# A change to a kernel

A Trainium2 kernel in raw Bass. Each change is traced through the code before it is run; then its result is given, and at the end why.

## The inputs

From the reference program:

~~~python
D_MODEL = 1024
BATCH = 1
SEQ = 512
DEPTH = 1
RET_HEADS = 4
RET_DK = 128
RET_DV = 128
RET_WIDTH = RET_HEADS * RET_DV
RET_CHUNK = 128
ROPE_BASE = 10000.0
DIFF_HEADS = 4
DIFF_DK = 64
DIFF_DV = 128
DIFF_WIDTH = DIFF_HEADS * DIFF_DV
Q_BLOCK = 128
MIX_WIDTH = RET_WIDTH + DIFF_WIDTH
COL_SIZES = (RET_HEADS * RET_DK, RET_HEADS * RET_DK, RET_WIDTH, RET_WIDTH,
             DIFF_HEADS * 2 * DIFF_DK, DIFF_HEADS * 2 * DIFF_DK, DIFF_WIDTH)
IN_COLS = sum(COL_SIZES)
COL_SPLITS = tuple(int(s) for s in np.cumsum(COL_SIZES)[:-1])
PEER_HEADS = 8
PEER_N_KEYS = 128
PEER_N_EXPERTS = PEER_N_KEYS * PEER_N_KEYS
PEER_D_QUERY = 256
PEER_D_HALF = PEER_D_QUERY // 2
PEER_TOPK = 16
PEER_TOKEN_CHUNK = 128
DEEPNORM_ALPHA = (2.0 * DEPTH) ** 0.25
DEEPNORM_BETA = (8.0 * DEPTH) ** -0.25
LN_EPS = 1e-5
kernel_name = "hymba_retnet_diffattn_peer_deepnorm"
_drawn_inputs = setup_inputs
def setup_inputs(seed: int = 0) -> dict:
    key = jax.random.key(seed)
    ks = jax.random.split(key, 24)
    nrm = lambda k, shape, s: jax.random.normal(k, shape, jnp.float32) * s
    L = DEPTH
    beta = DEEPNORM_BETA
    col_scale = jnp.concatenate([
        jnp.full((COL_SIZES[0] + COL_SIZES[1],), 1.0),
        jnp.full((COL_SIZES[2],), beta),
        jnp.full((COL_SIZES[3] + COL_SIZES[4] + COL_SIZES[5],), 1.0),
        jnp.full((COL_SIZES[6],), beta),
    ]).astype(jnp.float32)
    w_in = nrm(ks[1], (L, D_MODEL, IN_COLS), D_MODEL ** -0.5) * col_scale
    return {
        "x": nrm(ks[0], (BATCH, SEQ, D_MODEL), 1.0),
        "w_in": w_in,
        "ret_gn_g": 1.0 + nrm(ks[2], (L, RET_WIDTH), 0.02),
        "ret_gn_b": nrm(ks[3], (L, RET_WIDTH), 0.02),
        "diff_lambda_q1": nrm(ks[4], (L, DIFF_DK), 0.1),
        "diff_lambda_k1": nrm(ks[5], (L, DIFF_DK), 0.1),
        "diff_lambda_q2": nrm(ks[6], (L, DIFF_DK), 0.1),
        "diff_lambda_k2": nrm(ks[7], (L, DIFF_DK), 0.1),
        "diff_subln_g": 1.0 + nrm(ks[8], (L, DIFF_WIDTH), 0.02),
        "w_out": nrm(ks[9], (L, MIX_WIDTH, D_MODEL), MIX_WIDTH ** -0.5 * beta),
        "ln1_g": 1.0 + nrm(ks[10], (L, D_MODEL), 0.02),
        "ln1_b": nrm(ks[11], (L, D_MODEL), 0.02),
        "peer_w_query": nrm(ks[12], (L, D_MODEL, PEER_HEADS * PEER_D_QUERY), D_MODEL ** -0.5),
        "peer_sub_keys": nrm(ks[13], (L, PEER_HEADS, 2, PEER_N_KEYS, PEER_D_HALF), PEER_D_HALF ** -0.5),
        "peer_u": nrm(ks[14], (L, PEER_N_EXPERTS, D_MODEL), D_MODEL ** -0.5),
        "peer_v": nrm(ks[15], (L, PEER_N_EXPERTS, D_MODEL), beta),
        "ln2_g": 1.0 + nrm(ks[16], (L, D_MODEL), 0.02),
        "ln2_b": nrm(ks[17], (L, D_MODEL), 0.02),
    }
def setup_inputs(seed=0):
    import zlib
    import numpy as np
    out = dict(_drawn_inputs(seed))
    spreads = {}
    factors = {'ret_gn_g': 3.17, 'ret_gn_b': 3.066, 'diff_subln_g': 2.763, 'ln2_g': 2.856, 'ln2_b': 2.874}
    for name, (base, spread) in spreads.items():
        noise = np.random.default_rng([zlib.crc32(name.encode()), seed]).standard_normal(out[name].shape)
        drawn = base * np.exp(spread * noise) if base else spread * noise
        out[name] = __import__('jax').numpy.asarray(drawn.astype(out[name].dtype))
    for name, factor in factors.items():
        out[name] = (out[name] * factor).astype(out[name].dtype)
    return out
~~~

## The kernel

This version passes the check below. Parts that the changes do not touch are left out, as marked.

~~~python
import concourse.bass as bass
from concourse import mybir
from contextlib import ExitStack
fp32 = mybir.dt.float32
i32 = mybir.dt.int32
u32 = mybir.dt.uint32
ALU = mybir.AluOpType
ACT = mybir.ActivationFunctionType
AX = mybir.AxisListType
P = 128
S = 512
D = 1024
KD = D // P
NB = S // P
H = 4
HW = 512
DK = 64
# ... lines 18 to 20 left out
E = PH * TOPK
ALPHA = 2.0 ** 0.25
LAMBDA_INIT = 0.8 - 0.6
EPS = 1e-5
# ... lines 25 to 30 left out
HALF = 4
# ... lines 32 to 59 left out
RQ, RK, RV, RG, DQ, DKK, DV = range(7)
WIN, WOUT, WQ = 7, 2, 4
PER_WAVE = WIN + WOUT + WQ
ORDER = [[RQ, DQ, DKK, RK, RV, RG, DV], [RQ, RK, RV, RG, DQ, DKK, DV]]
# ... lines 64 to 74 left out
FILLS = proj_fills()
# ... lines 76 to 78 left out
def takes(n, who):
    return sum(f[3] == who for f in FILLS[:n])
# ... lines 81 to 84 left out
def fill_of(w, g):
    return [n for n, f in enumerate(FILLS) if f[:2] == (w, g)][-1]
WEIGH_AT = [None, (2, 1), (3, 1)]
OUT, TURN, ROW = "out", "turn", "row"
BESIDE = {1: [[(ROW, 0)], [(ROW, 1)], [(ROW, 2)], [(ROW, 3)], [(ROW, 4)]],
          2: [[(OUT, 0)], [(OUT, 1)], [(ROW, 5)], [(TURN, 1), (ROW, 6)], [(ROW, 7)]],
          3: [[(OUT, 0)], [(OUT, 1)], [(ROW, 8)], [(TURN, 2), (ROW, 9)], [(ROW, 10)]]}
BEFORE_QUERY = 11
BESIDE_HEAD = {1: 5, 2: 5, 3: 4}
AFTER_NORM = {1: 4, 2: 3, 3: 11}
def tiles_before(b):
    return b * (b + 1) // 2
def ring_slots(p):
    return range(QUAD_AT[p] * HALF, (QUAD_AT[p] + 1) * HALF)
def used(p):
    return QUAD_AT[:p + 1].count(QUAD_AT[p])
def landed(p):
    return 16 * used(p)
def uses_of(quad):
    return QUAD_AT.count(quad)
WEIGH = [(0, 2), (2, 3), (3, 4)]
def weighed_by(j):
    return [n for n, (lo, hi) in enumerate(WEIGH) if lo <= j * HALF // QUARTER < hi][0] + 1
def slot_of(table, e):
# ... lines 109 to 115 stand in the diff
            return ctx.enter_context(nc.sbuf_tensor(name, shape, dt))
        def sem(name):
            return ctx.enter_context(nc.semaphore(name))
        arena = sb("arena", [P, NS * 2 * D])
        fused = [arena[:, i * 2 * D:(i + 1) * 2 * D] for i in SLOTS]
        def part(at, n, pattern=None, **sizes):
            piece = arena[:, at:at + n]
            return piece.rearrange(pattern, **sizes) if pattern else piece
        K = 2 * D
        wide = part(0, K)
        dv = part(K, K, "p (b n) -> p b n", b=NB)
        qT = part(2 * K, 1536, "p (h t) -> p h t", h=H)
        rp = part(2 * K + 1536, 512, "p (c b n) -> p c b n", c=2, b=NB)
# ... lines 129 to 135 stand in the diff
        wt = part(8 * K, 4 * K, "p (i k n) -> p i k n", i=NW, k=KD)
        first_T = part(12 * K, D, "p (k t) -> p k t", k=KD)
        rest_T = part(12 * K + D, 3 * D, "p (k t) -> p k t", k=KD)
        wts = ([wt[:, i, :, :] for i in range(NW)]
               + [part((14 + 2 * i) * K, 2 * K, "p (k n) -> p k n", k=KD) for i in range(NW0 - NW)])
# ... lines 141 to 144 left out
        sT = wide[:, :].rearrange("p (j n) -> p j n", j=NB)
        mixT = wide[:, 0:D].rearrange("p (k t) -> p k t", k=KD)
        xs = sb("xs", [P, NB, D])
# ... lines 148 to 157 left out
        mask = sb("mask", [P, P])
# ... lines 159 to 166 left out
        iota_f = sb("iota_f", [P, TOPK])
        idx = sb("idx", [P, NB * E], i32)
        gate = sb("gate", [P, NB * E])
        fdiag = sb("fdiag", [P, ND, P])
        hid = sb("hid", [P, NB * E])
# ... lines 172 to 177 stand in the diff
        nmax = sb("nmax", [P, 2 * H])
        zsum = sb("zsum", [P, 2 * H])
        rz = sb("rz", [P, 2 * H])
        ssq = sb("ssq", [P, 4])
        lam_in = swish[:, 1, 0:4 * DK].rearrange("p (i n) -> p i n", i=4)
# ... lines 183 to 185 left out
                  3: dkT[:].rearrange("p h n -> p (h n)")}
        W = ctx.enter_context(nc.psum_tensor("W", [P, 4, HW], fp32))
        X = ctx.enter_context(nc.psum_tensor("X", [P, D], fp32))
        ACC = ctx.enter_context(nc.psum_tensor("ACC", [P, D], fp32))
# ... lines 190 to 195 stand in the diff
                i = n - AHEAD.start
                return ACC[:, i * HW:(i + 1) * HW] if i < 2 else X_BANKS[i - 2]
            return W[:, n % 3, :]
        def sum_of(b):
            return ACC2 if b % 2 else ACC[:]
# ... lines 201 to 209 left out
        tabs_landed = sem("tabs_landed")
# ... lines 211 to 219 left out
        ret_scored = sem("ret_scored")
        ret_mixed = sem("ret_mixed")
# ... lines 222 to 243 left out
        pair_gelu_ready = sem("pair_gelu_ready")
        pair_diag_ready = sem("pair_diag_ready")
        pair_gate_ready = sem("pair_gate_ready")
        proj_taken_dve = sem("proj_taken_dve")
# ... lines 248 to 253 stand in the diff
        ret_gated = sem("ret_gated")
        x1_ready = sem("x1_ready")
        experts_ready = sem("experts_ready")
        slot_used = [sem(f"slot_used{i}") for i in range(RING)]
# ... lines 258 to 265 left out
        dve_step = sem("dve_step")
# ... lines 267 to 273 left out
        def _(sp):
            def wait_used(w, i):
                if i < WIN:
                    sp.wait_ge(proj_ready, fill_of(w, ORDER[w][i]) + 1)
                elif i < WIN + WOUT:
                    sp.wait_ge(mixer_ready, 2 * WAVES[w][-1] + i - WIN + 1)
                else:
                    s = i - WIN - WOUT
                    sp.wait_ge(query_ready, (4 + 4 * (s + 1)) if w else s + 1)
            def load_w(w, i):
# ... lines 284 to 288 left out
                if i < WIN:
                    src = w_in[ORDER[w][i]]
                elif i < WIN + WOUT:
                    src = w_out[i - WIN]
                else:
                    src = w_query[i - WIN - WOUT]
                src = src.rearrange("p (k n) -> p k n", k=KD)
                if n == 0:
                    each = KD // PIECES
                    for c in range(PIECES):
                        ks = slice(c * each, (c + 1) * each)
                        sp.dma_start(wts[slot][:, ks, :], src[:, ks, :]).then_inc(first_landed[c], 16)
                else:
                    sp.dma_start(wts[slot], src).then_inc(w_landed[slot], 16)
            x_b = x.rearrange("(b p) d -> p b d", p=P)
            sp.dma_start(first_T, xT[:, 0:D].rearrange("p (k t) -> p k t", k=KD)).then_inc(xT_landed, 16)
            load_w(0, 0)
            load_w(0, 1)
            sp.dma_start(rp[:], rope.rearrange("p (c b n) -> p c b n", c=2, b=NB)).then_inc(rope_landed, 16)
            sp.dma_start(ident[:], ident_in).then_inc(rope_landed, 16)
            load_w(0, 2)
            sp.dma_start(mask[:], mask_in).then_inc(tabs_landed, 16)
# ... lines 311 to 317 stand in the diff
                load_w(0, i)
            sp.dma_start(xs[:, 0, :], x_b[:, 0, :]).then_inc(x_landed, 16)
            load_w(0, WIN)
            load_w(0, WIN + 1)
            sp.dma_start(rest_T, xT[:, D:4 * D].rearrange("p (k t) -> p k t", k=KD)).then_inc(xT_rest_landed, 16)
            for i, v in enumerate((ln1_g, ln1_b)):
                sp.dma_start(lng[:, i, :], v.partition_broadcast(P)).then_inc(ln1_landed, 16)
            load_w(1, 0)
            sp.dma_start(keys[:], keysT).then_inc(keys_landed, 16)
            load_w(0, WIN + WOUT)
            load_w(0, WIN + WOUT + 1)
            sp.dma_start(xs[:, 1:NB, :], x_b[:, 1:NB, :]).then_inc(x_rest_landed, 16)
# ... lines 330 to 333 left out
            sp.wait_ge(x1_ready, NB)
            for i, v in enumerate((ln2_g, ln2_b)):
                sp.dma_start(lng[:, i, :], v.partition_broadcast(P)).then_inc(ln2_landed, 16)
            for b in range(NB - 1):
                sp.wait_ge(block_done, b + 1)
                sp.dma_start(out[b * P:(b + 1) * P, :], xs[:, b, :]).then_inc(stored, 16)
            for half in range(2):
                cols = slice(half * HW, (half + 1) * HW)
                sp.wait_ge(block_done, NB + half)
                sp.dma_start(out[(NB - 1) * P:NB * P, cols], xs[:, NB - 1, cols]).then_inc(stored, 16)
            sp.wait_ge(stored, 16 * (NB + 1))
        @block.gpsimd
        def _(pool):
            nc.gpsimd.iota(iota_i[:], pattern=[[1, TOPK]], base=0, channel_multiplier=0).then_inc(iota_ready, 1)
            rows = uv.rearrange("e (c d) -> (e c) d", c=2)
# ... lines 349 to 354 left out
            def pair(n):
# ... lines 356 to 358 left out
                if n == 0:
                    pool.wait_ge(mixer_ready, 2 * NB)
# ... lines 361 to 364 left out
                elif n < NS and SLOTS[n] >= 14:
                    for r in (2 * (SLOTS[n] - 14), 2 * (SLOTS[n] - 14) + 1):
                        pool.wait_ge(slot_used[r], uses_of(r // HALF))
# ... lines 368 to 377 left out
            for p, (table, k) in enumerate(ROWS):
                if table == "U" and k * HALF % QUARTER == 0:
                    pool.wait_ge(experts_ready, k * HALF // QUARTER + 1)
                if p == 1:
                    pool.wait_ge(proj_ready, AHEAD.stop)
                if p == WIDE_FROM:
                    pool.wait_ge(ret_mixed, NB)
# ... lines 385 to 397 left out
        def _(pe):
            fill = [0]
            def add_rows(j, lo=0, hi=HALF):
                p = AT["V", j]
                at = PE_GROUPS.index(j) * HALF
# ... lines 403 to 409 stand in the diff
                        last = nc.tensor.matmul(
                            ACC[:, half * HW:(half + 1) * HW], fdiag[:, i % ND, :], ring[r][:, half * HW:(half + 1) * HW],
                            start=i == 0, stop=i == len(PE_GROUPS) * HALF - 1)
                    last.then_inc(slot_used[r], 1)
# ... lines 414 to 431 left out
            def fill_psum(w, g, part, blocks, midway=None, at=KD // 2):
# ... lines 433 to 443 left out
                elif n >= 3 and n - 3 not in AHEAD:
                    who = FILLS[n - 3][3]
                    pe.wait_ge(proj_taken_act if who == "act" else proj_taken_dve, takes(n - 2, who))
# ... lines 447 to 482 left out
            def mix_0():
                pe.wait_ge(proj_taken_act, takes(fill_of(0, RV) + 1, "act"))
                retention_mix(0)
            def diff_scores_0():
                pe.wait_ge(proj_taken_act, takes(fill_of(0, DKK) + 1, "act"))
# ... lines 488 to 498 left out
            def diff_mix_0():
                pe.wait_ge(a_taken, H)
                pe.wait_ge(proj_taken_dve, takes(fill_of(0, RG) + 1, "dve"))
                pe.wait_ge(proj_taken_act, takes(fill_of(0, DV) + 1, "act"))
# ... lines 503 to 506 left out
            def turn_half_0(half):
                pe.wait_ge(mix_ready if half else ret_gated, 1)
                src = work[:, HW:2 * HW] if half else swish[:, 0, :]
# ... lines 510 to 512 left out
            def out_0():
                def part(half, ks, taken):
                    pe.wait_ge(mix_taken, taken)
                    slot, count = wslot(0, WIN + half)
                    pe.wait_ge(w_landed[slot], count)
                    for k in ks:
                        last = nc.tensor.matmul(X_BANKS[half], mixT[:, k, :], wts[slot][:, k, :],
                                                start=(k == 0), stop=(k == KD - 1))
                    return last
# ... lines 522 to 524 left out
                for half in range(2):
                    part(half, range(4, 8), 2).then_inc(mixer_ready, 1)
# ... lines 527 to 536 left out
            def retention_step(t):
                if t == 0:
                    pe.wait_ge(rot_taken, rots(len(FILLS)))
                    pe.wait_ge(proj_taken_act, takes(fills_before_diff, "act"))
                if 0 < t <= len(RETENTION):
                    b, keys_of = RETENTION[t - 1]
                    if keys_of is None:
                        retention_mix(b)
                    else:
                        for jb in keys_of:
                            retention_score(b, jb)
            def retention_score(b, jb):
# ... lines 549 to 567 stand in the diff
                q = b - 1
                keys_n = (b + 1) * P
                if h:
                    pe.wait_ge(exps_ready, H * b + h)
                elif b > 1:
                    pe.wait_ge(mix_taken, 2 * b)
                else:
                    pe.wait_ge(proj_taken_act, takes(fill[0], "act"))
# ... lines 576 to 579 left out
            def attend(b, beside):
                for h in range(H):
                    if h < H - 1:
                        score(b, h + 1)
                    for what, j in beside[h]:
                        if what == TURN:
                            turn_x1(j, X_BANKS)
                        elif what == OUT:
                            out_part(b - 1, j, 0, KD - 2)
                        else:
                            add_rows(j, 0, HALF - 1)
# ... lines 591 to 597 stand in the diff
                        last = nc.tensor.transpose(W[:, 3, kb * P:(kb + 1) * P], probs[:, 0, kb * P:(kb + 1) * P], ident[:])
                    last.then_inc(a_turned, 1)
                    what, j = beside[h][-1]
                    if what == OUT:
                        out_part(b - 1, j, KD - 2, KD)
# ... lines 603 to 614 left out
            def turn_mixed(b):
                pe.wait_ge(mix_ready, b + 1)
                for half in range(2):
                    for k in range(4):
                        src = swish[:, b - 1, :] if half == 0 else work[:, HW:2 * HW]
# ... lines 620 to 695 left out
        def _(act):
            fill = [0]
            def take_rotated(w):
# ... lines 699 to 704 left out
                nc.scalar.activation(dst, W[:, 3, :].rearrange("p (h t) -> p h t", h=H), ACT.Copy).then_inc(rot_taken, 1)
                rotated[0] += 1
            rotated = [0]
            def take_fill(w, blocks):
# ... lines 709 to 711 left out
                g, part = FILLS[n][1], FILLS[n][2]
                bank = W[:, n % 3, :]
                if g == RG:
# ... lines 715 to 718 left out
                    else:
                        act.wait_ge(rot_ready, rots(n))
                        act.wait_ge(proj_taken_dve, takes(n, "dve"))
                        dst = work[:, HW:2 * HW]
                    nc.scalar.activation(dst, bank, ACT.Tanh, scale=0.5).then_inc(tanh_ready, 1)
                elif g not in (RQ, RK):
                    act.wait_ge(proj_ready, n + 1)
                    if g == RV:
                        dst, src = rv[:, part, :], bank
                    elif g == DV:
                        dst, src = dv[:, part, :], bank
                    elif part is None:
                        src = bank.rearrange("p (h t) -> p h t", h=H)
                        dst = dqT[:, :, 0:P] if g == DQ else dkT[:, :, 0:P]
                    else:
                        src = bank[:, 0:n_tok]
                        dst = dqT[:, part, :] if g == DQ else dkT[:, part, toks]
                    nc.scalar.activation(dst, src, ACT.Copy).then_inc(proj_taken_act, 1)
# ... lines 737 to 739 left out
            def project_0():
# ... lines 741 to 746 left out
                for i in range(2 * H):
                    last = nc.scalar.activation(
                        probs[:, i // H, i % H * P:(i % H + 1) * P], X[:, i * P:(i + 1) * P], ACT.Exp,
                        bias=nmax[:, i:i + 1], scale=DK ** -0.5, accum_out=zsum[:, i:i + 1])
# ... lines 751 to 753 left out
                nc.scalar.activation(aT, ACC[:, HW:2 * HW], ACT.Copy).then_inc(a_taken, H)
# ... lines 755 to 759 left out
            def take_half_0(half):
                act.wait_ge(mix_turned, half + 1)
                nc.scalar.activation(mixT[:, 4 * half:4 * half + 4, :],
                                     W[:, 1 - half, :].rearrange("p (k t) -> p k t", k=4), ACT.Copy).then_inc(mix_taken, 1)
            def project_1():
                for f in FILLS[fill[0]:]:
# ... lines 766 to 771 stand in the diff
                for m in range(HALF):
                    i, e = at + m, j * HALF + m
                    if i >= ND:
                        r, count = slot_of("V", PE_GROUPS[(i - ND) // HALF] * HALF + (i - ND) % HALF)
                        act.wait_ge(slot_used[r], count)
                    nc.scalar.activation(fdiag[:, i % ND, :], ident[:], ACT.Copy,
                                         scale=gate[:, e:e + 1]).then_inc(diag_ready, 1)
            def attention(b, beside):
                keys_n = (b + 1) * P
                for h in range(H):
# ... lines 782 to 784 left out
                    for c in range(2):
                        last = nc.scalar.activation(probs[:, c, 0:keys_n], W[:, c, 0:keys_n], ACT.Exp,
                                                    bias=nmax[:, c:c + 1], scale=DK ** -0.5, accum_out=zsum[:, c:c + 1])
# ... lines 788 to 798 left out
                    nc.scalar.activation(aT[:, 0:keys_n], W[:, 3, 0:keys_n], ACT.Copy).then_inc(a_taken, 1)
# ... lines 800 to 809 left out
            def take_mixed(b):
                for half in range(2):
                    act.wait_ge(mix_turned, 2 * b + half + 1)
                    nc.scalar.activation(mixT[:, 4 * half:4 * half + 4, :],
                                         W[:, half, :].rearrange("p (k t) -> p k t", k=4),
                                         ACT.Copy).then_inc(mix_taken, 1)
            def take_x1(b, banks):
                for half in range(2):
                    act.wait_ge(x1_turned, 2 * b + half + 1)
                    nc.scalar.activation(act_T(slice(4 * half, 4 * half + 4), b * P, (b + 1) * P),
                                         banks[half].rearrange("p (k t) -> p k t", k=4),
                                         ACT.Copy).then_inc(x1_taken, 1)
            def query(w, blocks):
                n_tok = len(blocks) * P
                for n in range(4, 20) if w else range(4):
# ... lines 825 to 829 left out
                    src = W[:, 2 + n % 2, :]
                    if w:
                        dst, src = qq[:, n % 4, 0:n_tok], src[:, 0:n_tok]
                    else:
                        dst, src = qq[:, :, 0:P], src.rearrange("p (i t) -> p i t", i=4)
                    nc.scalar.activation(dst, src, ACT.Copy).then_inc(query_taken, 1)
                    if not w or n % 4 == 3:
                        s = n // 4 - 1 if w else n
                        for j, b in enumerate(blocks):
# ... lines 839 to 843 left out
                            nc.scalar.activation(scores[b][:, s * HW:(s + 1) * HW], W[:, m % 2, :],
                                                 ACT.Copy).then_inc(scores_stored, 1)
# ... lines 846 to 857 left out
            def pair_group(g):
# ... lines 859 to 863 left out
                for n in range(lo, hi):
# ... lines 865 to 869 left out
                    nc.scalar.activation(fdiag[:, n % ND, :], ident[:], ACT.Copy,
                                         scale=gate[:, E + n:E + n + 1]).then_inc(pair_diag_ready, 1)
# ... lines 872 to 887 left out
        def _(dve):
            steps = [0]
            def link(ins):
                steps[0] += 1
                ins.then_inc(dve_step, 1)
                dve.wait_ge(dve_step, steps[0])
            def links(made):
                for ins in made:
                    steps[0] += 1
                    ins.then_inc(dve_step, 1)
                dve.wait_ge(dve_step, steps[0])
            TT = nc.vector.tensor_tensor
            TS = nc.vector.tensor_scalar
            STT = nc.vector.scalar_tensor_tensor
# ... lines 902 to 909 left out
            def weighed_sum(i):
# ... lines 911 to 917 left out
                STT(out=xs[:, 0, :], in0=ring[r], scalar=gate[:, e:e + 1], in1=xs[:, 0, :],
                    op0=ALU.mult, op1=ALU.add).then_inc(slot_used[r], 1)
# ... lines 920 to 925 left out
            def weigh(g):
# ... lines 927 to 929 left out
                TT(out=gate[:, cols], in0=gate[:, cols], in1=hid[:, cols], op=ALU.mult).then_inc(pair_weighed, 1)
# ... lines 931 to 936 left out
            def weights(call):
# ... lines 938 to 945 left out
                link(TT(out=g, in0=g, in1=gsum[:, 0:heads].unsqueeze(2).to_broadcast([P, heads, TOPK]), op=ALU.mult))
                dve.wait_ge(gelu_ready, calls)
                TT(out=gate[:, cols], in0=gate[:, cols], in1=hid[:, cols], op=ALU.mult).then_inc(weights_ready, 1)
                dve.wait_ge(weights_ready, calls)
            def residual(b):
# ... lines 951 to 958 stand in the diff
                    link(STT(out=t, in0=y, scalar=-0.5, in1=y, op0=ALU.mult, op1=ALU.mult))
                    link(TT(out=t, in0=t, in1=v, op=ALU.mult))
                    link(STT(out=v if step == 2 else y, in0=t, scalar=1.5, in1=y, op0=ALU.add, op1=ALU.mult))
            def statistics(src, col):
                v, h, y, t = lnr[:, col:col + 1], rstd[:, 0:1], root[:, 0, 0:1], root[:, 1, 0:1]
# ... lines 964 to 977 left out
            def join_sums(b):
                if b == 0:
# ... lines 980 to 982 left out
                    TT(out=xs[:, b, :], in0=xs[:, b, :], in1=sum_of(b), op=ALU.add).then_inc(sum_read, 1)
                else:
                    dve.wait_ge(pairs_summed, b * E)
                    STT(out=xs[:, b, :], in0=xs[:, b, :], scalar=ALPHA, in1=sum_of(b), op0=ALU.mult,
                        op1=ALU.add).then_inc(sum_read, 1)
                dve.wait_ge(sum_read, b + 1)
            def finish(b):
                dve.wait_ge(ln2_landed, 32)
                if b < NB - 1:
                    normalise(b, xs[:, b, :], lng, NB + b).then_inc(block_done, 1)
                else:
                    statistics(xs[:, b, :], NB + b)
                    for half in range(2):
# ... lines 996 to 998 left out
                        STT(out=piece, in0=piece, scalar=lnr[:, NB + b:NB + b + 1], in1=t, op0=ALU.mult,
                            op1=ALU.add).then_inc(block_done, 1)
            def rotary(n):
                b = FILLS[n][2]
                src = fill_bank(n).rearrange("p (h n) -> p h n", h=H)
# ... lines 1004 to 1014 left out
                TT(out=t[:, :, 64:P], in0=src[:, :, 0:64], in1=sin, op=ALU.mult).then_inc(proj_taken_dve, 1)
                dve.wait_ge(proj_taken_dve, takes(n + 1, "dve"))
                link(TT(out=a[:, :, 0:64], in0=a[:, :, 0:64], in1=t[:, :, 0:64], op=ALU.subtract))
                TT(out=a[:, :, 64:P], in0=a[:, :, 64:P], in1=t[:, :, 64:P], op=ALU.add).then_inc(rot_ready, 1)
            def swish_gate(n):
                w, b = FILLS[n][0], FILLS[n][2]
                dve.wait_ge(tanh_ready, gates(n) + 1)
                STT(out=swish[:, b - WAVES[w][0], :], in0=work[:, HW:2 * HW] if w else probs[:, 0, :], scalar=1.0,
# ... lines 1023 to 1058 stand in the diff
                link(TT(out=W[:, 0:2, b * P:keys_n], in0=W[:, 0:2, b * P:keys_n],
                        in1=mask[:].unsqueeze(1).to_broadcast([P, 2, P]), op=ALU.add))
                link(nc.vector.reduce_max(smax[:, 0:2], W[:, 0:2, 0:keys_n], AX.X))
                TS(nmax[:, 0:2], smax[:, 0:2], -DK ** -0.5, None, ALU.mult).then_inc(max_ready, 1)
            def softmax_join(b, h):
# ... lines 1064 to 1068 left out
                STT(out=probs[:, 0, 0:keys_n], in0=probs[:, 0, 0:keys_n], scalar=rz[:, 0:1], in1=probs[:, 1, 0:keys_n],
                    op0=ALU.mult, op1=ALU.add).then_inc(a_ready, 1)
            def softmax_max_0():
# ... lines 1072 to 1075 left out
                TS(nmax[:], smax[:], -DK ** -0.5, None, ALU.mult).then_inc(max_ready, H)
            def softmax_join_0():
# ... lines 1078 to 1081 left out
                scale = rz[:].rearrange("p (c h) -> p c h", c=2)
                links([TT(out=both[:, c], in0=both[:, c], in1=scale[:, c, :].unsqueeze(2).to_broadcast([P, H, P]),
                          op=ALU.mult) for c in range(2)])
                TT(out=probs[:, 0, :], in0=probs[:, 0, :], in1=probs[:, 1, :], op=ALU.add).then_inc(a_ready, H)
            def diff_norm(b):
                dve.wait_ge(squares_ready, b + 1)
# ... lines 1088 to 1094 stand in the diff
                ins.then_inc(mix_ready, 1)
            def ln1(b):
                if b == 1:
                    dve.wait_ge(x_rest_landed, 16)
                dve.wait_ge(mixer_ready, 2 * (b + 1))
                STT(out=xs[:, b, :], in0=xs[:, b, :], scalar=ALPHA, in1=X[:], op0=ALU.mult,
                    op1=ALU.add).then_inc(out_read, 1)
                dve.wait_ge(out_read, b + 1)
                normalise(b, xs[:, b, :], lng, b).then_inc(x1_ready, 1)
            def retrieve(b, s):
                best_keys(b, s)
                best_pairs()
                best_experts(b, s)
            def best_keys(b, s):
                dve.wait_ge(scores_stored, 4 + 3 * s + b if b else s + 1)
                sc = [scores[b][:, s * HW + i * P:s * HW + (i + 1) * P] for i in (0, 2, 1, 3)]
                left = [cand[:, i * P:(i + 1) * P] for i in range(4)]
                links([nc.vector.max(best_v[:, i, 0:8], sc[i]) for i in range(4)])
                links([nc.vector.match_replace(left[i], best_v[:, i, 0:8], sc[i], LOWEST) for i in range(4)])
                links([nc.vector.max_index(best_i[:, i, 0:8], best_v[:, i, 0:8], sc[i]) for i in range(4)]
                      + [nc.vector.max(best_v[:, i, 8:16], left[i]) for i in range(4)])
                links([nc.vector.max_index(best_i[:, i, 8:16], best_v[:, i, 8:16], left[i]) for i in range(4)])
            def best_pairs():
                v = best_v[:].rearrange("p (c h) k -> p c h k", c=2)
                link(TT(out=cand[:, 0:2 * TOPK * TOPK].rearrange("p (h a b) -> p h a b", h=2, a=TOPK),
                        in0=v[:, 0, :, :].unsqueeze(3).to_broadcast([P, 2, TOPK, TOPK]),
                        in1=v[:, 1, :, :].unsqueeze(2).to_broadcast([P, 2, TOPK, TOPK]), op=ALU.add))
                c = [cand[:, h * 256:(h + 1) * 256] for h in range(2)]
                tp = [top_p[:, h * TOPK:(h + 1) * TOPK] for h in range(2)]
                links([nc.vector.max(top_v[:, h, 0:8], c[h]) for h in range(2)])
                links([nc.vector.max_index(tp[h][:, 0:8], top_v[:, h, 0:8], c[h]) for h in range(2)])
                links([nc.vector.match_replace(c[h], top_v[:, h, 0:8], c[h], LOWEST) for h in range(2)])
                links([nc.vector.max(top_v[:, h, 8:16], c[h]) for h in range(2)])
                links([nc.vector.max_index(tp[h][:, 8:16], top_v[:, h, 8:16], c[h]) for h in range(2)])
            def best_experts(b, s):
                at = b * E + s * QUARTER
                n = 2 * TOPK
                halves = ((ALU.logical_shift_right, 4), (ALU.bitwise_and, 15))
                links([TS(pos_u[:, c, :], top_p[:], arg, None, op) for c, (op, arg) in enumerate(halves)])
                onehot = cand[:].rearrange("p (e a) -> p e a", a=TOPK)
                pick = cand[:].rearrange("p (i k a) -> p i k a", i=4, k=TOPK)
                link(TT(out=onehot, in0=pos_u[:].rearrange("p c e -> p (c e)").unsqueeze(2).to_broadcast([P, 2 * n, TOPK]),
                        in1=iota_f[:].unsqueeze(1).to_broadcast([P, 2 * n, TOPK]), op=ALU.is_equal))
                link(TT(out=pick, in0=pick, in1=best_i[:].unsqueeze(2).to_broadcast([P, 4, TOPK, TOPK]), op=ALU.mult))
                link(nc.vector.reduce_sum(sel[:].rearrange("p c e -> p (c e)"), onehot, AX.X))
                link(TT(out=gate[:, at:at + n].rearrange("p (h k) -> p h k", h=2), in0=top_v[:],
                        in1=top_v[:, :, 0:1].to_broadcast([P, 2, TOPK]), op=ALU.subtract))
                if b == 0:
                    link(TS(sel[:, 1, :], sel[:, 1, :], 2.0, None, ALU.mult))
                STT(out=idx[:, at:at + n], in0=sel[:, 0, :], scalar=float(P if b else 2 * P), in1=sel[:, 1, :],
                    op0=ALU.mult, op1=ALU.add).then_inc(experts_ready, 1)
# ... lines 1146 to 1149 left out
            dve.wait_ge(lam_landed, 64)
            lam_v = lam_in[:].rearrange("p (a b) n -> p a b n", b=2)
            link(TT(out=lam_v[:, :, 0, :], in0=lam_v[:, :, 0, :], in1=lam_v[:, :, 1, :], op=ALU.mult))
            nc.vector.reduce_sum(lam[:, 0:2], lam_v[:, :, 0, :], AX.X).then_inc(lam_dots_ready, 1)
# ... lines 1154 to 1167 stand in the diff
            diff_norm(0)
            dve.wait_ge(x_landed, 16)
            dve.wait_ge(ln1_landed, 32)
            ln1(0)
            taken = [0]
            def rows(n):
                for k in range(taken[0], taken[0] + n):
                    if k < E:
                        dot(k)
                    else:
                        weighed_sum(k - E)
                taken[0] += n
            retrieve(0, 0)
            retrieve(0, 1)
            for i, n in enumerate(fills_of(1, RQ) + fills_of(1, RK) + fills_of(1, RG)):
                if FILLS[n][1] == RG:
                    rows(2 * HALF)
                    swish_gate(n)
# ... lines 1186 to 1204 stand in the diff
                    if b > 1 and h == 2:
                        rows(2)
                        ln1(b - 1)
                    else:
                        rows(BESIDE_HEAD[b])
# ... lines 1210 to 1227 left out
            for g, (lo, hi) in enumerate(GROUPS):
# ... lines 1229 to 1246 left out
                elif g < 93 and g % 32 == 4:
                    finish(g // 32)
            join_sums(NB - 1)
            finish(NB - 1)
def constants():
# ... lines 1252 to 1267 stand in the diff
def kernel(**inputs):
    import numpy as np
    import concourse.bacc as bacc
    from concourse.bass_utils import run_bass_kernel_spmd
    given = {n: np.asarray(a)[0] for n, a in inputs.items()}
    xt = given["x"].T.reshape(KD, P, S).transpose(1, 0, 2)
    given["xT"] = np.concatenate([xt[:, :, 0:P].reshape(P, -1), xt[:, :, P:S].reshape(P, -1)], axis=1)
    for name in ("w_in", "w_out", "peer_w_query"):
# ... lines 1276 to 1283 stand in the diff
        a = np.ascontiguousarray(given[name])
# ... lines 1285 to 1290 stand in the diff
~~~

## The check

Each version is built for the chip and then run in the instruction-level simulator with its race detector on. The run must end, and the outputs must be finite and agree with the reference within bounds. A version can fail by a data race, a semaphore race, a deadlock, NaN or inf, wrong values, a read of memory that it has not written, or a refusal by the build. The simulator fills memory that was never written with NaN and refuses most reads of bytes that still belong to an earlier tile.

## Change 1, to the kernel above

~~~diff
--- before.py
+++ after.py
@@ -109,7 +109,7 @@
     p = AT[table, e // HALF]
     return ring_slots(p)[e % HALF], used(p)
 def build(nc, x, xT, w_in, ret_gn_g, ret_gn_b, lq1, lk1, lq2, lk2, subln_g, w_out, ln1_g, ln1_b,
-          w_query, keysT, uv, ln2_g, ln2_b, decay, rope, ident_in, mask_in, decay_far, out):
+          w_query, keysT, uv, ln2_g, ln2_b, decay, rope, ident_in, mask_in, out):
     ctx = ExitStack()
     with ctx:
         def sb(name, shape, dt=fp32):
@@ -129,7 +129,9 @@
         dqT = part(3 * K, 1536, "p (h t) -> p h t", h=H)
         swish = part(3 * K + 1536, 1536, "p (i n) -> p i n", i=3)
         work = part(3 * K + 3072, D)
-        dec = part(5 * K, D, "p (c n) -> p c n", c=2)
+        near = part(5 * K, HW)
+        across = part(5 * K + HW, 3 * H, "p (o h) -> p o h", o=3)
+        eps_in = part(5 * K + HW + 3 * H, H)
         gn = part(5 * K + D, 1536, "p (i n) -> p i n", i=3)
         attn = part(6 * K + 512, 1536)
         keys = part(7 * K, K, "p (c n) -> p c n", c=HC)
@@ -172,6 +174,12 @@
         st = sb("st", [P, 4, 6])
         mv = sb("mv", [P, 4, 2])
         rstd = sb("rstd", [P, 4])
+        row_eps = sb("row_eps", [P, H])
+        ret_mv = work[:, 0:6 * H].rearrange("p (q h c) -> p q h c", q=3, h=H)
+        ret_scale = work[:, 6 * H:9 * H]
+        ret_bias = work[:, 9 * H:12 * H]
+        ret_root = work[:, 12 * H:18 * H].rearrange("p (i n) -> p i n", i=2)
+        ret_out = attn[:, :].rearrange("p (q n) -> p q n", q=3)
         lnr = sb("lnr", [P, 2 * NB])
         root = sb("root", [P, 2, 4])
         smax = sb("smax", [P, 2 * H])
@@ -190,6 +198,7 @@
         def act_T(ks, lo, hi):
             return first_T[:, ks, lo:hi] if lo < P else rest_T[:, ks, lo - P:hi - P]
         X_BANKS = [X[:, half * HW:(half + 1) * HW] for half in range(2)]
+        RET_BANKS = [W[:, 3, :], X_BANKS[0], X_BANKS[1], W[:, 3, :]]
         ACC2 = W[:, 2:4, :].rearrange("p a n -> p (a n)")
         def fill_bank(n):
             if n in AHEAD:
@@ -248,6 +257,9 @@
         rot_ready = sem("rot_ready")
         ret_decayed = sem("ret_decayed")
         ret_normed = sem("ret_normed")
+        ret_scaled = sem("ret_scaled")
+        ret_scales_ready = sem("ret_scales_ready")
+        ret_applied = sem("ret_applied")
         max_ready = sem("max_ready")
         a_ready = sem("a_ready")
         mix_ready = sem("mix_ready")
@@ -311,7 +323,7 @@
             for i, v in enumerate((lq1, lk1, lq2, lk2)):
                 sp.dma_start(lam_in[:, i, :], v.partition_broadcast(P)).then_inc(lam_landed, 16)
             load_w(0, 3)
-            sp.dma_start(dec[:], decay).then_inc(tabs_landed, 16)
+            sp.dma_start(part(5 * K, HW + 4 * H), decay).then_inc(tabs_landed, 16)
             for i, v in enumerate((ret_gn_g, ret_gn_b, subln_g)):
                 sp.dma_start(gn[:, i, :], v.partition_broadcast(P)).then_inc(tabs_landed, 16)
             for i in range(4, WIN):
@@ -403,7 +415,8 @@
                 for m, r in list(enumerate(ring_slots(p)))[lo:hi]:
                     i = at + m
                     if i == 0:
-                        pe.wait_ge(ret_decayed, tiles_before(NB))
+                        pe.wait_ge(ret_decayed, NB)
+                        pe.wait_ge(ret_scaled, tiles_before(NB - 1))
                     pe.wait_ge(row_landed[r], landed(p))
                     pe.wait_ge(diag_ready, i + 1)
                     for half in range(2):
@@ -549,19 +562,23 @@
                 q = b - (b > 0)
                 n = tiles_before(b) + jb
                 if n > 2:
-                    pe.wait_ge(ret_decayed, n - 1)
+                    was_b, was_jb = (b - 1, jb + b % 2) if jb < 2 else (b, jb - 2)
+                    if was_b == was_jb:
+                        pe.wait_ge(ret_decayed, was_b + 1)
+                    else:
+                        pe.wait_ge(ret_scaled, tiles_before(was_b - 1) + was_jb + 1)
                 for h in range(H):
                     bank = ACC[:, jb % 2 * HW:(jb % 2 + 1) * HW]
                     last = nc.tensor.matmul(bank[:, h * P:(h + 1) * P], kT[:, h, jb * P:(jb + 1) * P],
                                             qT[:, h, q * P:(q + 1) * P], start=True, stop=True)
                 last.then_inc(ret_scored, 1)
             def retention_mix(b):
-                pe.wait_ge(ret_decayed, tiles_before(b + 1))
-                if b > 1:
-                    pe.wait_ge(ret_normed, b)
+                pe.wait_ge(ret_decayed, b + 1)
+                if b:
+                    pe.wait_ge(ret_scaled, tiles_before(b))
                 for h in range(H):
                     for jb in range(b + 1):
-                        last = nc.tensor.matmul(W[:, 3, h * P:(h + 1) * P], sT[:, jb, h * P:(h + 1) * P],
+                        last = nc.tensor.matmul(RET_BANKS[b][:, h * P:(h + 1) * P], sT[:, jb, h * P:(h + 1) * P],
                                                 rv[:, jb, h * P:(h + 1) * P], start=(jb == 0), stop=(jb == b))
                 last.then_inc(ret_mixed, 1)
             def score(b, h):
@@ -591,7 +608,7 @@
                     n = H * b + h
                     pe.wait_ge(a_ready, n + 1)
                     if b == 1 and h == 0:
-                        pe.wait_ge(ret_normed, NB)
+                        pe.wait_ge(ret_applied, 1)
                     else:
                         pe.wait_ge(a_taken, n)
                     for kb in range(b + 1):
@@ -766,6 +783,26 @@
                     if fill[0] == len(FILLS) - 1:
                         gelu_0(0)
                     take_fill(1, WAVES[1])
+                    for b, jb in OFF_TILES.get(fill[0] - 1 - fill_of(1, RG) - 1, ()):
+                        scale_scores(b, jb)
+                act.wait_ge(ret_scales_ready, 1)
+                for q in range(3):
+                    for h in range(H):
+                        n = q * H + h
+                        last = nc.scalar.activation(ret_out[:, q, h * P:(h + 1) * P], RET_BANKS[q + 1][:, h * P:(h + 1) * P],
+                                                    ACT.Identity, bias=ret_bias[:, n:n + 1], scale=ret_scale[:, n:n + 1])
+                last.then_inc(ret_applied, 1)
+            OFF_TILES = {1: [(1, 0)], 3: [(2, 0), (2, 1)], 6: [(3, 0), (3, 1)], 7: [(3, 2)]}
+            def scale_scores(b, jb):
+                act.wait_ge(ret_scored, tiles_before(b) + jb + 1)
+                act.wait_ge(ret_mixed, b)
+                if b == 1:
+                    act.wait_ge(proj_taken_dve, takes(len(FILLS), "dve"))
+                src = ACC[:, jb % 2 * HW:(jb % 2 + 1) * HW]
+                for h in range(H):
+                    last = nc.scalar.activation(sT[:, jb, h * P:(h + 1) * P], src[:, h * P:(h + 1) * P], ACT.Copy,
+                                                scale=across[:, b - jb - 1, h:h + 1])
+                last.then_inc(ret_scaled, 1)
             def diagonals(j):
                 at = PE_GROUPS.index(j) * HALF
                 act.wait_ge(weights_ready, weighed_by(j))
@@ -951,8 +988,8 @@
                 r, count = slot_of("U", E - 1)
                 dve.wait_ge(slot_used[r], count)
                 link(TS(xs[:, b, :], xs[:, b, :], ALPHA, None, ALU.mult))
-            def inverse_root(v, n):
-                y, t = root[:, 0, 0:n], root[:, 1, 0:n]
+            def inverse_root(v, n, tmp):
+                y, t = tmp[:, 0, 0:n], tmp[:, 1, 0:n]
                 link(TS(t.bitcast(i32), v.bitcast(i32), 1, None, ALU.arith_shift_right))
                 link(TS(y.bitcast(i32), t.bitcast(i32), -1.0, float(0x5F3759DF), ALU.mult, ALU.add))
                 for step in range(3):
@@ -1023,36 +1060,40 @@
                     in1=W[:, n % 3, :], op0=ALU.add, op1=ALU.mult).then_inc(proj_taken_dve, 1)
             def fills_of(w, g):
                 return [n for n, f in enumerate(FILLS) if f[0] == w and f[1] == g]
-            def decay_scores(b, jb):
-                off = b - jb
-                dve.wait_ge(ret_scored, tiles_before(b) + jb + 1)
-                src = ACC[:, jb % 2 * HW:(jb % 2 + 1) * HW]
-                if off < 2:
-                    TT(out=sT[:, jb, :], in0=src, in1=dec[:, off, :], op=ALU.mult).then_inc(ret_decayed, 1)
-                else:
-                    for h in range(H):
-                        ins = STT(out=sT[:, jb, h * P:(h + 1) * P], in0=src[:, h * P:(h + 1) * P],
-                                  scalar=decay_far[h] ** (off - 1), in1=dec[:, 1, h * P:(h + 1) * P],
-                                  op0=ALU.mult, op1=ALU.mult)
-                    ins.then_inc(ret_decayed, 1)
-            def retention_norm(b):
-                R = W[:, 3, :]
-                q = b - (b > 0)
-                dve.wait_ge(ret_mixed, b + 1)
+            def decay_scores(b):
+                dve.wait_ge(ret_scored, tiles_before(b) + b + 1)
+                src = ACC[:, b % 2 * HW:(b % 2 + 1) * HW]
+                TT(out=sT[:, b, :], in0=src, in1=near, op=ALU.mult).then_inc(ret_decayed, 1)
+            def retention_norm_0():
+                R = RET_BANKS[0]
+                dve.wait_ge(ret_mixed, 1)
                 links([nc.vector.bn_stats(st[:, h, :], R[:, h * P:(h + 1) * P]) for h in range(H)])
                 links([nc.vector.bn_aggr(mv[:, h, :], st[:, h, :]) for h in range(H)])
-                link(TS(rstd[:], mv[:, :, 1], EPS, None, ALU.add))
-                inverse_root(rstd[:], H)
+                link(TT(out=rstd[:], in0=mv[:, :, 1], in1=row_eps[:], op=ALU.add))
+                inverse_root(rstd[:], H, root)
                 for h in range(H):
                     ins = TS(work[:, h * P:(h + 1) * P], R[:, h * P:(h + 1) * P], mv[:, h, 0:1], rstd[:, h:h + 1],
                              ALU.subtract, ALU.mult)
-                    if h == H - 1:
-                        ins.then_inc(ret_normed, 1)
-                dve.wait_ge(ret_normed, b + 1)
+                ins.then_inc(ret_normed, 1)
+                dve.wait_ge(ret_normed, 1)
                 link(TT(out=work[:, 0:HW], in0=work[:, 0:HW], in1=gn[:, 0, :], op=ALU.mult))
                 link(TT(out=work[:, 0:HW], in0=work[:, 0:HW], in1=gn[:, 1, :], op=ALU.add))
-                if b:
-                    link(TT(out=swish[:, q, :], in0=work[:, 0:HW], in1=swish[:, q, :], op=ALU.mult))
+            def retention_statistics(b):
+                R = RET_BANKS[b]
+                dve.wait_ge(ret_mixed, b + 1)
+                links([nc.vector.bn_stats(st[:, h, :], R[:, h * P:(h + 1) * P]) for h in range(H)])
+                links([nc.vector.bn_aggr(ret_mv[:, b - 1, h, :], st[:, h, :]) for h in range(H)])
+            def retention_scales():
+                by_block = ret_scale.rearrange("p (q h) -> p q h", q=3)
+                link(TT(out=by_block, in0=ret_mv[:, :, :, 1], in1=row_eps[:].unsqueeze(1).to_broadcast([P, 3, H]), op=ALU.add))
+                inverse_root(ret_scale, 3 * H, ret_root)
+                STT(out=ret_bias.rearrange("p (q h) -> p q h", q=3), in0=ret_mv[:, :, :, 0], scalar=-1.0, in1=by_block,
+                    op0=ALU.mult, op1=ALU.mult).then_inc(ret_scales_ready, 1)
+            def retention_gate():
+                dve.wait_ge(ret_applied, 1)
+                for i, op in ((0, ALU.mult), (1, ALU.add)):
+                    link(TT(out=ret_out, in0=ret_out, in1=gn[:, i, :].unsqueeze(1).to_broadcast([P, 3, HW]), op=op))
+                link(TT(out=swish[:], in0=ret_out, in1=swish[:], op=ALU.mult))
             def softmax_max(b, h):
                 keys_n = (b + 1) * P
                 dve.wait_ge(diff_scored, H * b + h + 1)
@@ -1088,7 +1129,7 @@
                 if b:
                     dve.wait_ge(mix_turned, 2 * b)
                 link(TS(rstd[:], ssq[:], 1.0 / P, EPS, ALU.mult, ALU.add))
-                inverse_root(rstd[:], H)
+                inverse_root(rstd[:], H, root)
                 for h in range(H):
                     ins = STT(out=work[:, HW + h * P:HW + (h + 1) * P], in0=W[:, 2, h * P:(h + 1) * P],
                               scalar=rstd[:, h:h + 1], in1=gn[:, 2, h * P:(h + 1) * P], op0=ALU.mult, op1=ALU.mult)
@@ -1154,14 +1195,15 @@
             dve.wait_ge(tabs_landed, 5 * 16)
             link(TS(gn[:, 0:2, :], gn[:, 0:2, :], 0.5, None, ALU.mult))
             link(TS(gn[:, 2, :], gn[:, 2, :], 1.0 - LAMBDA_INIT, None, ALU.mult))
+            link(nc.vector.tensor_copy(row_eps[:], eps_in))
             softmax_max_0()
             rotary(fills_of(0, RK)[0])
             dve.wait_ge(lam_exp_ready, 1)
             link(TT(out=lam[:, 1:2], in0=lam[:, 3:4], in1=lam[:, 2:3], op=ALU.subtract))
             link(TS(lam[:, 0:1], lam[:, 1:2], -LAMBDA_INIT, None, ALU.add))
             softmax_join_0()
-            decay_scores(0, 0)
-            retention_norm(0)
+            decay_scores(0)
+            retention_norm_0()
             swish_gate(fills_of(0, RG)[0])
             dve.wait_ge(proj_taken_dve, takes(fill_of(0, RG) + 1, "dve"))
             TT(out=swish[:, 0, :], in0=work[:, 0:HW], in1=swish[:, 0, :], op=ALU.mult).then_inc(ret_gated, 1)
@@ -1186,19 +1228,29 @@
                 else:
                     rows(HALF)
                     rotary(n)
-                if i in (5, 6):
-                    retrieve(0, i - 3)
+                if i == 5:
+                    retrieve(0, 2)
+                elif i == 6:
+                    best_keys(0, 3)
             dve.wait_ge(rot_turned, rots(len(FILLS)))
             rows(HALF)
-            for b in range(1, NB):
-                for jb in range(b + 1):
-                    decay_scores(b, jb)
-                    if jb % 2:
-                        rows(HALF)
-                if b > 1:
-                    rows(HALF)
-                retention_norm(b)
+            decay_scores(1)
+            rows(HALF)
+            retention_statistics(1)
+            best_pairs()
+            rows(HALF)
+            decay_scores(2)
+            rows(HALF)
+            retention_statistics(2)
+            best_experts(0, 3)
+            rows(HALF)
+            decay_scores(3)
+            rows(2 * HALF)
+            retention_statistics(3)
+            retention_scales()
             weights(0)
+            rows(HALF)
+            retention_gate()
             for b in range(1, NB):
                 for h in range(H):
                     softmax_max(b, h)
@@ -1252,16 +1304,17 @@
     import numpy as np
     log_g = np.log1p(-(2.0 ** (-5.0 - np.arange(H))))
     i = np.arange(P)
-    rel = (i[None, :] - i[:, None])[:, None, :]
-    near = np.where(rel >= 0, np.exp(np.maximum(rel, 0) * log_g[None, :, None]), 0.0)
-    far = np.exp((rel + P) * log_g[None, :, None])
-    decay = (np.stack([near, far], axis=1) * P ** -0.5).reshape(P, 2, HW)
+    left = np.exp((P - 1 - i)[:, None] * log_g[None, :]) * P ** -0.5
+    near = (i[None, None, :] >= i[:, None, None]) * left[:, :, None]
+    across = left[:, None, :] * np.exp(P * np.arange(1, NB)[None, :, None] * log_g[None, None, :])
+    row_eps = EPS * np.exp(2.0 * (P - 1 - i)[:, None] * log_g[None, :])
+    decay = np.concatenate([near.reshape(P, -1), across.reshape(P, -1), row_eps], axis=1)
     ang = np.arange(S)[:, None] * (10000.0 ** (-np.arange(64) / 64.0))[None, :]
     rope = np.stack([np.cos(ang), np.sin(ang)]).reshape(2, NB, P, 64).transpose(2, 0, 1, 3).reshape(P, -1)
     mask = np.where(i[None, :] > i[:, None], MASKED, 0.0)
     f = np.float32
     return {"decay": decay.astype(f), "rope": rope.astype(f), "ident_in": np.eye(P, dtype=f),
-            "mask_in": mask.astype(f)}, [float(v) for v in np.exp(P * log_g)]
+            "mask_in": mask.astype(f)}
 INPUTS = ["x", "xT", "w_in", "ret_gn_g", "ret_gn_b", "diff_lambda_q1", "diff_lambda_k1", "diff_lambda_q2",
           "diff_lambda_k2", "diff_subln_g", "w_out", "ln1_g", "ln1_b", "peer_w_query", "keysT", "uv",
           "ln2_g", "ln2_b", "decay", "rope", "ident_in", "mask_in"]
@@ -1276,8 +1329,7 @@
         given[name] = given[name].reshape(KD, P, -1, HW).transpose(2, 1, 0, 3).reshape(-1, P, KD * HW)
     given["keysT"] = given["peer_sub_keys"].transpose(3, 0, 1, 2).reshape(P, HC, P)
     given["uv"] = np.concatenate([given["peer_u"], given["peer_v"]], axis=1)
-    tables, decay_far = constants()
-    given.update(tables)
+    given.update(constants())
     nc = bacc.Bacc("TRN2", target_bir_lowering=False, num_devices=1)
     arrays, aps = {}, []
     for name in INPUTS:
@@ -1285,6 +1337,6 @@
         arrays[name] = a
         aps.append(nc.dram_tensor(name, a.shape, mybir.dt.from_np(a.dtype), kind="ExternalInput").ap())
     out = nc.dram_tensor("out", (S, D), fp32, kind="ExternalOutput").ap()
-    build(nc, *aps, decay_far, out)
+    build(nc, *aps, out)
     r = run_bass_kernel_spmd(nc, [arrays], core_ids=[0])
     return r.results[0]["out"].reshape(1, S, D)
~~~

### Trace

**Step 1. Hunks in order.**
- `build` drops `decay_far`.
- `dec` (arena 5K, 1024 wide) becomes `near` (512), `across` (12) and `eps_in` (4).
- New `row_eps`; views `ret_mv`, `ret_scale`, `ret_bias`, `ret_root` in `work[:, 0:72]`; `ret_out` over all of `attn`.
- `RET_BANKS` is W3, X0, X1, W3. New semaphores are `ret_scaled`, `ret_scales_ready`, `ret_applied`.
- The table DMA is 528 columns.
- `add_rows`, `retention_score`, `retention_mix` and the first attention transpose get new waits.
- ACT gains `scale_scores`, `OFF_TILES` and 12 Identity activations.
- `inverse_root` takes a scratch argument.
- DVE: diagonal-only decay, `retention_norm_0`, statistics, scales, gate, and a new order of rows and retrieval.
- `constants()` and its callers change.

**Step 2. Is the algebra equal?** The old weight for key j, query i, block offset o is g^(i-j+128o)/sqrt(128). The new one is g^(127-j+128o)/sqrt(128), the old one times g^(127-i), a factor of the output row and head only. Group norm removes it if epsilon is scaled by g^(2(127-i)). `row_eps` is `EPS * np.exp(2.0 * (P - 1 - i) ...)`, with the query on the partition. `near` is [j, h, i] with mask i >= j. `across[:, b - jb - 1, h]` at (3,0) is index 2, holding exponent 3*128. The smallest head-0 factor is about exp(-16), finite in fp32. Bias = -mean*rstd and scale = rstd give the normalised value. Values agree.

**Step 3. Sizes and views.** 512+12+4 = 528 = `HW + 4 * H`, below `gn` at 5K+1024. `ret_mv` takes 24, scale 24:36, bias 36:48, root 48:72 = 2*12, matching n = 12. `attn` is 1536 = 3*512. Identity with [P,1] scale and bias from SBUF and a PSUM source is legal on ScalarE. No VectorE operation added takes two PSUM inputs.

**Step 4. Does each ACC bank wait name the right reader?** `ret_scaled` counts (1,0)=1, (2,0)=2, (2,1)=3, (3,0)=4, (3,1)=5, (3,2)=6.
- (2,0): was (1,0), scaled >= 1, bank 0. Right.
- (2,1): was (1,1), decayed >= 2, bank 1. Right.
- (2,2): was (2,0), scaled >= tiles_before(1)+1 = 2. Right.
- (3,0): was (2, 0+1) = (2,1), scaled >= 3. That is bank 1, yet (3,0) writes bank 0, last read for (2,2).
- (3,1): was (2,2), decayed >= 3, likewise crossed.
- (3,2): scaled >= 4; (3,3): scaled >= 5. Both right.

**Step 5. Is the crossing at block 3 a race?** `retention_mix(2)` waits `ret_decayed` >= 3 and `ret_scaled` >= 3, which covers both readers, provided it precedes the scores of block 3 on PE. `RETENTION` is left out. The removed wait for n = 6 was `ret_decayed` >= 5, covering tiles 0 to 4 and not tile 5 in bank 0, so the race-free version also needed mix 2 in front. That hidden list is unchanged, and the order follows.

**Step 6. Writes to `sT`.** ACT writes `sT[:, 0]` for block 2 after `ret_mixed` >= 2, when mix 1 has read it; for block 3 after >= 3. DVE writes `sT[:, b]` for its own b, not yet read by any mix. Mix b waits decayed b+1 and scaled tiles_before(b): 1, 3, 6 for b = 1, 2, 3, exactly the totals. The earlier `mixT` bytes were read by the first output projection, ahead of the scores on PE, whose `ret_scored` ACT waits for.

**Step 7. Does ACT see the table DMA?** ACT has no `tabs_landed` wait in `scale_scores`. At b = 1 it waits `proj_taken_dve` for all DVE takes; DVE passed `tabs_landed` >= 80 before the last of those. Landed data is ordered.

**Step 8. PSUM collisions.** The Trainium skill's PSUM page makes two engines in one bank and quadrant an error, reads included. ACT reads ACC bank 0 for (1,0) while DVE reads bank 1. DVE reads (2,2) in bank 0 only after PE's overwrite, which followed ACT. Mixes go to X0, X1 and W3; statistics for b wait `ret_mixed` >= b+1. ACT's application waits `ret_scales_ready`, after every statistics read. Step 0 on PE waits `rot_taken`, so X and W3 are drained of projections. The first W3 transpose waits `ret_applied`. ACC rows wait decayed 4 and scaled 6, both final totals.

**Step 9. Lifetimes in `work` and `attn`.** `ret_mv` must survive several `rows` calls. The body of `dot` is left out; ACT may write `work[:, HW:2*HW]` during rows in the fill loop, so a 1024-wide scratch there would already race. `ret_out` starts after DVE's `rot_turned` wait. ACT's first attention exponential waits `max_ready`, issued on DVE after `retention_gate` and its linked final multiply. The three `swish` blocks keep order.

**Step 10. Can ACT and PE lock?** ACT scales after its fill number 1, 3, 6 and 7 past RG. PE's scores for (2,2) need ACT's step at 3, and (3,2) needs the one at 6. PE positions are hidden; five or so steps for blocks 1 and 2 fit these numbers, and PE can run three fills ahead of takes. `gelu_0(0)` sits before the last fill, after all scaling; DVE reaches 64 rows before `retention_statistics(2)`. No printed line closes a cycle.

**Step 11. Row counts.** Old before attention: 48+28 = 76. New before `retention_statistics(3)`: 52, 56, 60, 64, 68, 76, the same 76, so the `WIDE_FROM` wait on `ret_mixed` sees no new demand. After `weights(0)` comes `rows(HALF)`, 80. Would rows 76 to 79 need a ring slot freed by PE's V rows, which follow score(1,1) and hence DVE's first softmax maximum? `QUAD_AT` is left out. By then experts of quarter 2 are ready and all mixes are done, so only ring capacity matters. It stays open. Later rows run four ahead; the tail is left out as well.

**Step 12. Split retrieval.** `best_keys(0, 3)` leaves `best_v` and `best_i`; `best_pairs` rewrites `cand` before use and `best_experts` rewrites it again. Row 96 is first to need `experts_ready` 4, far after row 64, where `best_experts(0, 3)` runs. `weights(0)` covers quarters 0 and 1.

**Step 13. Forecast.** The riskiest new access is ACT's `ret_out` over `probs` and `aT`, closed by `dve.wait_ge(ret_applied, 1)` ahead of the softmax maxima, with W3 closed by `pe.wait_ge(ret_applied, 1)`. The leftover risk is a deadlock through the extra four rows or the hidden PE schedule. A pass is the likeliest result.

Verdict before the run: it passes the check (chance of passing: 79 in 100).

### Result

The version failed with a data race.

~~~text
RaceCondition: Single-core race (core 0)
READ(xs) without proper synchronization with prior op WRITE(xs) which is DVE instruction #552, but this READ is only synchronized with DVE instructions through #551.
Prior Instruction I-7775 : DVE TensorScalarPtr wait:S[row_landed12]>=112 out=[dt.float32@xs_set:[[4096, 128], [1, 1024]]] in=[dt.float32@arena_set+4096:[[36864, 128], [1, 1024]], dt.float32@gate_set+48:[[512, 128], [1, 1]], dt.float32@xs_set:[[4096, 128], [1, 1024]]] op0=AluOpType.mult reverse0=False op1=AluOpType.add reverse1=False apply_transpose=False is_tensor_scalar_addr=False is_scalar_tensor_tensor=True is_tensor_tensor_scan=False negate_second_output=False  update:S[slot_used12]++1
Current Instruction I-7777 : DVE TensorScalarPtr wait:S[slot_used7]>=16 out=[dt.float32@xs_set:[[4096, 128], [1, 1024]]] in=[dt.float32@xs_set:[[4096, 128], [1, 1024]], 1.189207115002721] op0=AluOpType.mult reverse0=False op1=AluOpType.bypass reverse1=False apply_transpose=False is_tensor_scalar_addr=False is_scalar_tensor_tensor=False is_tensor_tensor_scan=False negate_second_output=False  update:S[dve_step]++1
~~~

## Trying a fix

The message sets a write of `xs` by I-7775, the `STT` of `weighed_sum` for `gate` column 48, against I-7777, the `ALPHA` multiply of `residual`. I-7777 waits only `slot_used7>=16`, the slot of U row `E - 1`, while I-7775 increments `slot_used12`. So `residual` assumes that the last row before it is a dot, and a V row came first; scaling its sum by `ALPHA` would be wrong too. The old code took 48 + 28 = 76 rows before attention. The change takes the same 76 by `retention_statistics(3)`, then adds `rows(HALF)` after `weights(0)`: 80. The fixed counts of the attention loop then likely carry row 128 ahead of the hidden `residual` call. One repair is to restore 76. A wait alone would leave the wrong scaling. Halving `rows(2 * HALF)` keeps the rows beside ScalarE's application.

~~~diff
--- before.py
+++ after.py
@@ -1246,5 +1246,5 @@
             rows(HALF)
             decay_scores(3)
-            rows(2 * HALF)
+            rows(HALF)
             retention_statistics(3)
             retention_scales()
~~~

The counts become 72 before `retention_statistics(3)` and 76 before attention, so every later `rows` call takes its old rows and `residual` again precedes the first `weighed_sum`. `weights(0)` still follows 64 dots, and mix 3 needs no row from VectorE after `decay_scores(3)`. Rows 72 to 75 now fall between `weights(0)` and `retention_gate`, where four rows already ran. What remains is a later fault that the stopped run hid, in values or in a left-out part. Chance of passing: 87 in 100.

The patched version passed the check.

The pass confirms that 76 rows before attention suffice. The patch cures the fault: the ALPHA multiply again precedes every `weighed_sum`, with no wait added. It gives up four of the eight rows between `decay_scores(3)` and `retention_statistics(3)`. Dropping the `rows(HALF)` after `weights(0)` would restore the same total, untested. The place of the `residual` call stays a guess at left-out lines. The patched version was not run on a chip.

## Why change 1 failed

The rule that decides the case is the checker's: a read must be ordered after the write before it, on one engine too. The Trainium skill's VectorE page agrees: the drain between two VectorE instructions does not make a read-after-write safe. Before the change, too, the multiply in `residual(0)` waited for no `weighed_sum`: the row count alone kept every `weighed_sum` behind it, and the `link` on the multiply ordered those later rows after its write. By the code, the early expert terms would be scaled by 1.189 even in an ordered run, so a chip would give wrong values too.

The trace in hindsight. Step 11 went wrong. It counted correctly to 80, then asked only whether rows 76 to 79 could obtain ring slots, and ended with "Later rows run four ahead; the tail is left out as well." It took being ahead to matter only for capacity. The printed `rows` changes operation at `k < E`, and the printed end of `residual` waits for the use of row `E - 1` and for no `weighed_sum`. Adding the printed `BESIDE_HEAD`, the `rows(2)` branch and, if it is taken once after each block's norm, `AFTER_NORM` to 76 gives 128 two heads into block 3; from 80 it gives 132. The step never made that sum.

Step 13 carried the extra rows forward only as a deadlock risk. Step 5 said "the order follows" while resting on the unprinted `RETENTION`; the passing run reports no fault there, but the printed lines do not close it. The row counts in steps 10 and 12 recount correctly.

To carry over. When a change adds or moves calls that advance a shared row counter, total the counter through to where its work changes kind, here `k < E`, and check that every one-off step tied to that boundary, here the ALPHA scaling, still falls on it.
